# A change to a kernel

A Trainium2 kernel in raw Bass. Each change is traced through the code before it is run; then its result is given, and at the end why.

## The inputs

From the reference program:

~~~python
D_MODEL = 1024
BATCH = 1
SEQ = 512
DEPTH = 1
DEC_BATCH = 8
DEC_SEQ = 8
PAST_LEN = 2048
PAGE_SIZE = 128
HEAD_DIM = 64
A_WINDOWS = (128, 512, 2048)
A_DILATIONS = (1, 4, 16)
A_GROUPS = 3
A_HEADS_PER_GROUP = 4
A_HEADS = A_GROUPS * A_HEADS_PER_GROUP
A_OUT = A_HEADS_PER_GROUP * HEAD_DIM
B_HEADS = 8
B_OUT = B_HEADS * HEAD_DIM
Q_BLOCK = 128
ROPE_THETA = 10000.0
RMS_EPS = 1e-6
FORGET_BIAS = 2.0
N_EXPERT_GROUPS = 4
EXPERTS_PER_GROUP = 8
INNER_TOP_K = 2
EXPERT_HIDDEN = 256
IN_SPLITS = (A_HEADS * HEAD_DIM, A_HEADS * HEAD_DIM, A_HEADS * HEAD_DIM, B_OUT, B_OUT, B_OUT, B_HEADS, D_MODEL, D_MODEL)
IN_WIDTH = sum(IN_SPLITS)
kernel_name = 'hybrid_dilated_fox_hmoe_step'
~~~

The reference program's inputs, by name, type and shape:

~~~text
x_prompt: float32 [1, 512, 1024]
x_sample: float32 [8, 8, 1024]
cache_a1_kv: float32 [1, 8, 128, 2, 4, 64]
cache_a2_kv: float32 [1, 8, 512, 2, 4, 64]
cache_a3_kv: float32 [1, 8, 2048, 2, 4, 64]
cache_b_k: float32 [1, 160, 128, 8, 64]
cache_b_v: float32 [1, 160, 128, 8, 64]
cache_b_logf: float32 [1, 160, 128, 8]
page_table: int32 [8, 16]
c_prompt: float32 [1, 1024]
c_sample: float32 [8, 1024]
w_ada: float32 [1, 1024, 6144]
b_ada: float32 [1, 6144]
g_pre_mix: float32 [1, 1024]
g_post_mix: float32 [1, 1024]
g_pre_ffn: float32 [1, 1024]
g_post_ffn: float32 [1, 1024]
w_in: float32 [1, 1024, 5896]
b_f: float32 [1, 8]
w_pa: float32 [1, 256, 1024]
w_pb: float32 [1, 512, 1024]
w_o: float32 [1, 1024, 1024]
w_router_group: float32 [1, 1024, 4]
b_router_group: float32 [1, 4]
w_router_expert: float32 [1, 4, 1024, 8]
b_router_expert: float32 [1, 4, 8]
w_exp_gate: float32 [1, 4, 8, 1024, 256]
w_exp_up: float32 [1, 4, 8, 1024, 256]
w_exp_down: float32 [1, 4, 8, 256, 1024]
~~~

## The kernel

This version passes the check below. Parts that the changes do not touch are left out, as marked.

~~~python
import numpy as np
import concourse.bass as bass
from concourse import mybir
from concourse.alu_op_type import AluOpType as ALU
from contextlib import ExitStack
F32 = mybir.dt.float32
I32 = mybir.dt.int32
U32 = mybir.dt.uint32
ACT = mybir.ActivationFunctionType
AX = mybir.AxisListType.X
ds = bass.ds
P = 128
D = 1024
KD = D // P
SEQ, NSEQ, DEC = 512, 8, 8
NS = NSEQ * DEC
NT = SEQ + NS
HALF_D = D // 2
TILES = SEQ // P + 1
ROWS = [P] * (TILES - 1) + [NS]
PAST, PAGE = 2048, 128
PAGES = PAST // PAGE
POOL = 5 * NSEQ * PAGES // 4
HD = 64
GROUPS, AH, BH = 3, 4, 8
AW, BW = GROUPS * AH * HD, BH * HD
QA, KA, VA = 0, AW, 2 * AW
QB, KB, VB = 3 * AW, 3 * AW + BW, 3 * AW + 2 * BW
FL = 3 * AW + 3 * BW
QKV = FL + BH
CH = 8
CW = QKV // CH
ADA = 6 * D // 512
ADA_A = 4
# ... lines 35 to 43 left out
OVER = NT * TOPK // SLOTS
BLOCKS = EXPERTS + OVER
EXPERT_W = (2 * HID * D + HID * D) // P
GATE_UP, DOWN = slice(0, 2 * HID * D // P), slice(2 * HID * D // P, EXPERT_W)
W_SLOTS = 4
RING = 6
KV_RING = 6
RING_AT = VA + AH * HD
# ... lines 52 to 58 stand in the diff
    def __call__(self, ins):
        self.n += 1
        ins.then_inc(self.sem, 1)
        self.eng.wait_ge(self.sem, self.loop + self.n)
class Memory:
    def slot(self, u):
        return self.w[:, u * EXPERT_W:(u + 1) * EXPERT_W]
    def weights(self, b):
        return (self.slot(0), self.slot(2), self.slot(3), self.slot(1), self.turned[:, 0:EXPERT_W],
                self.mods[:, :, :].rearrange("p a n -> p (a n)"))[b % RING]
def build(nc, I, O):
    with ExitStack() as ctx:
        m = Memory()
        m.sb = lambda name, shape, dt=F32: ctx.enter_context(nc.sbuf_tensor(name, shape, dt))
# ... lines 73 to 80 left out
        m.hT = m.turned[:, 0:KD * NT].rearrange("p (k n) -> p k n", n=NT)
        prompt_o = m.turned[:, KD * NT:KD * NT + 6 * SEQ].rearrange("p (k n) -> p k n", n=SEQ)
        sample_o = m.turned[:, KD * NT + 6 * SEQ:].rearrange("p (k n) -> p k n", n=NS)
        m.oaT, m.obT, m.oaS, m.obS = prompt_o[:, 0:2, :], prompt_o[:, 2:6, :], sample_o[:, 0:2, :], sample_o[:, 2:6, :]
        m.in_mods = m.mods[:, :, :].rearrange("p a n -> p (a n)")
        m.ring = [m.qkv[:, i, RING_AT:RING_AT + GRANULE] for i in RING_TILES] + [m.in_mods[:, 2 * GRANULE:3 * GRANULE]]
        m.low = [m.qkv[:, i, 0:RING_AT] for i in range(TILES)]
        m.sc = m.spare[:, 0:2 * (PAST + NS)]
        m.sg = m.spare[:, 2 * (PAST + NS):2 * (PAST + NS) + 2 * KD * NS].rearrange("p (c b n) -> p c b n", b=2, n=NS)
        m.banks = [ctx.enter_context(nc.psum_tensor(f"bank{b}", [P, 512], F32)) for b in range(8)]
        m.h2 = nc.dram_tensor("h2", (NT, D), F32, kind="Internal").ap()
        m.y = nc.dram_tensor("y", (2 * TOPK * NT, D // 2), F32, kind="Internal").ap()
        m.terms = nc.dram_tensor("terms", (1 + NSEQ, 4 * D), F32, kind="Internal").ap()
# ... lines 94 to 100 left out
        m.wp_in, m.wo_in = [ctx.enter_context(nc.semaphore(n)) for n in ("w_p", "w_o")]
# ... lines 102 to 118 left out
        m.w_in = [ctx.enter_context(nc.semaphore(f"w_expert_in{u}")) for u in range(RING)]
# ... lines 120 to 131 left out
def constants():
# ... lines 133 to 136 left out
    pos[SEQ:NT] = PAST + np.tile(np.arange(DEC), NSEQ)
# ... lines 138 to 167 left out
    before = ((pg // PAGES == col // PAGES) & (pg < col)).astype(np.float32)
# ... lines 169 to 191 left out
def parts(i, width):
# ... lines 193 to 195 left out
def window_keys_in(eng, I, slot, arrived, u, g):
    name, t, t0 = window_of(g)
    n = min(t, 2)
    src = I[name][4 * u:4 * u + 4].rearrange("s (i c t) n -> (s i) t c n", c=4, t=t)[:, t0:t0 + n, :, 0:AH * HD]
    for x in range(n):
        dst = slot[:, x * 4 * AH * HD:(x + 1) * 4 * AH * HD].rearrange("p (c n) -> p c n", c=4)
        eng.dma_start(dst, src[:, x]).then_inc(arrived, 16)
def window_values_in(eng, I, slot, arrived, u, g):
    name, t, t0 = window_of(g)
    n = min(t, 2)
    for j in range(4):
        src = I[name][4 * u + j].rearrange("(p t) n -> p t n", t=t)[:, t0:t0 + n, AH * HD:2 * AH * HD]
        dst = slot[:, j * n * AH * HD:(j + 1) * n * AH * HD].rearrange("p (t n) -> p t n", t=n)
        eng.dma_start(dst, src).then_inc(arrived, 16)
def prompt_rows(O, m, g, part):
    keep, col = min(WIN[g], SEQ) // P, (KA, VA)[part]
    src = m.qkv[:, 4 - keep:4, col + g * AH * HD:col + (g + 1) * AH * HD]
# ... lines 213 to 217 left out
def ada_in(sp, I, m, x):
    g, k = x // KD, x % KD
    src = I["w_ada"][ADA_A + 4 * g:ADA_A + 4 * g + 4].rearrange("c p (k n) -> p c k n", k=KD)[:, :, k, :]
    sp.dma_start(m.ada_w[:, x % 2], src).then_inc(m.ada_in[x % 2], 16)
def phase_a(nc, I, O, m):
    with ExitStack() as ctx:
        sb = lambda name, shape, dt=F32: ctx.enter_context(nc.sbuf_tensor(name, shape, dt))
        used = []
        def sem(name):
            used.append(ctx.enter_context(nc.semaphore("a_" + name)))
            return used[-1]
        RING = 2
# ... lines 230 to 273 left out
        HALF = KD // 2
# ... lines 275 to 277 left out
        T, MODT = lambda i, b: m.banks[2 * (i % 2) + b], m.banks[6]
        @block.sync
        def _(sp):
            sp.dma_start(ct[:], I["cond"]).then_inc(cond, 16)
            for i in range(TILES):
                src = I["x_prompt"][i * P:(i + 1) * P, :] if i < last else I["x_sample"]
# ... lines 284 to 287 left out
            def piece(n):
                f, j = n // 4, n % 4
                src = I["w_ada"][0:ADA_A].rearrange("(t f) p (k n) -> p f t k n", f=2, k=KD)[:, f, :, 2 * j:2 * j + 2, :]
                sp.dma_start(piece_buf[n], src).then_inc(piece_in[SPOT[n]], 16)
            def half_chunk(f):
                cols = slice(HALF * CW * f, HALF * CW * (f + 1))
# ... lines 294 to 340 left out
        def _(pe):
# ... lines 342 to 350 left out
            def turn_mod(f):
# ... lines 352 to 354 left out
                for q in range(2):
                    at = slice(256 * f + q * P, 256 * f + (q + 1) * P)
# ... lines 357 to 526 left out
        def _(dve):
# ... lines 528 to 555 left out
            for f in range(2):
# ... lines 557 to 559 left out
                cols = MODT[:, 256 * f:256 * f + 256].rearrange("p (q s r) -> p q s r", q=2, s=4)
                nc.vector.tensor_copy(shT[:, HALF * f:HALF * f + HALF, :].rearrange("p (s q) r -> p q s r", q=2), cols[:, :, 0:2, 0:1 + NSEQ]).then_inc(cols_ok, 1)
                for s in range(2):
                    at = slice(HALF * f + 2 * s, HALF * f + 2 * s + 2)
# ... lines 564 to 638 left out
def phase_b(nc, I, O, m):
    with ExitStack() as ctx:
        sb = lambda name, shape, dt=F32: ctx.enter_context(nc.sbuf_tensor(name, shape, dt))
        def sem(name):
            m.finished.append(ctx.enter_context(nc.semaphore("b_" + name)))
            return m.finished[-1]
# ... lines 645 to 672 left out
        both = sb("bias_or_qk", [P, BH * SEQ + 4 * SEQ])
# ... lines 674 to 686 left out
        S = lambda e, b: m.banks[2 * (e % 2) + b]
# ... lines 688 to 713 left out
        def turned_to(kind, p, g, a):
            if kind == "b":
                return qk_b[:, p % 2, a, :], lambda bank: bank[:, :]
            dst = qk_a[:, p, 2 * g + a, :]
# ... lines 718 to 777 left out
        def _(pe):
# ... lines 779 to 785 left out
            def scores(e, n):
# ... lines 787 to 790 left out
                rows = lambda b: slice(64 * b, 64 * b + 64)
# ... lines 792 to 889 left out
        def _(act):
            def turn(kind, p, g):
# ... lines 892 to 894 left out
                dst, src = turned_to(kind, p, g, 0)
# ... lines 896 to 915 left out
            def outputs(n):
# ... lines 917 to 920 left out
                elif kind == "a":
# ... lines 922 to 925 left out
                    for b in range(2):
                        nc.scalar.activation(nat[n % 2][:, HD * b:HD * (b + 1)], OUT[:, HD * b:HD * (b + 1)], ACT.Copy,
                                             scale=den[:, 1, n, b:b + 1]).then_inc(nat_out, 1)
# ... lines 929 to 941 left out
        def _(dve):
            V = nc.vector
            def turn(kind, p, g):
# ... lines 945 to 947 left out
                dst, src = turned_to(kind, p, g, 1)
                V.tensor_copy(dst, src(S(at_front[turns[x]], 1))).then_inc(turn_d, 1)
# ... lines 950 to 1011 left out
            V.transpose(m.own_b[0:NS, 1], m.qkv[0:NS, 4, KB:KB + BW].rearrange("p (f j) -> p f j", j=32)).then_inc(own_t, 1)
            V.tensor_copy(m.vn[:, AW:AW + BW], m.qkv[0:NS, 4, VB:VB + BW]).then_inc(own_d, 1)
# ... lines 1014 to 1032 left out
def phase_c(nc, I, O, m):
    UNITS = [("a", 0), ("a", 1), ("b", 0), ("b", 1)]
    COUNT = [7, 7, PAGES, PAGES]
    STEPS = [(u, part, g) for u in range(len(UNITS)) for part in "kv" for g in range(COUNT[u])]
    N = len(STEPS)
    at = {x: n for n, x in enumerate(STEPS)}
# ... lines 1039 to 1041 left out
    AT = 13
    kind = lambda u: UNITS[u][0]
    own = lambda u: UNITS[u][1]
    TAIL, TAIL_SLOTS = 12, (4, 5, 0)
    slot_of = [n % KV_RING if n < N - TAIL else TAIL_SLOTS[(n - N + TAIL) % 3] for n in range(N)]
    before = [max((x for x in range(n) if slot_of[x] == slot_of[n]), default=None) for n in range(N)]
# ... lines 1048 to 1087 left out
    by_act = lambda x: uses[x][0] == "probs"
    act_num, dve_num = {}, {}
# ... lines 1090 to 1108 stand in the diff
        kt = m.in_mods[:, 0:2 * GRANULE].rearrange("p (u n) -> p u n", u=2)
        pt = sb("prob_t", [P, 2, 2, 4, 16, DEC])
# ... lines 1111 to 1113 left out
        mask_b, mask_a, own_head, fold_b, fold_a, to_b, to_a, one_seq = (consts[:, lo:hi] for lo, hi in zip(cuts[:-1], cuts[1:]))
        mask_b = mask_b.rearrange("p (u r) -> p u r", u=2)
        mask_a = mask_a.rearrange("p (u r) -> p u r", u=2)
        to_b = to_b.rearrange("p (h r) -> p h r", h=2)
# ... lines 1118 to 1124 stand in the diff
        dn = sb("denom", [P, 2, 2])
        one = sb("shares_of", [P, 2, 4])
# ... lines 1127 to 1139 stand in the diff
        cum = m.sc[:, 2048 + PAGE * BH:2048 + 2 * PAGE * BH].rearrange("p (h k) -> p h k", k=PAGE)
        early = bias[:].rearrange("p a n -> p (a n)")
        page_c = early[:, 0:PAGE + 2 * NS]
        pgt, seqof, tri8 = page_c[:, 0:PAGE], page_c[:, PAGE:PAGE + NS], page_c[0:NS, PAGE + NS:PAGE + 2 * NS]
# ... lines 1144 to 1148 left out
        ccum = nc.dram_tensor("c_past", (2, BH, 4, PAST), F32, kind="Internal").ap()
        page_in = [sem(f"page_in{x}") for x in range(KV_RING)]
# ... lines 1151 to 1162 stand in the diff
        S = lambda x: m.banks[x % 2]
        PB = lambda x: m.banks[2 + x % 2]
        GATE, BOTH = m.banks[4], m.banks[5]
# ... lines 1166 to 1181 left out
        def _(sp):
            ids = sorted(x.num for x in m.finished)
            assert ids == list(range(ids[0], ids[-1] + 1))
            sp.sem_clear(range(ids[0], ids[-1] + 1))
            def window(n):
# ... lines 1187 to 1198 stand in the diff
                if x >= 2:
                    sp.wait_ge(s_out, chunk_at[(u, 2 * (x - 2) + 1)] + 1)
                elif own(u):
                    sp.wait_ge(s_out, chunk_at[(u - 1, 2 * (x + 2) + 1)] + 1)
                for h in range(2):
# ... lines 1204 to 1225 stand in the diff
                        if t == (first + 4 * (x - 1) + 1 if x >= 2 else first - 4):
                            past_bias(u, x)
                if t == 13:
                    sp.wait_ge(terms, 3)
                    for j in range(4):
# ... lines 1231 to 1237 stand in the diff
            slots = EXPERT_W // D
            by_slot = m.slot(1).rearrange("p (k n) -> p k n", n=D)
            sp.wait_ge(v_used, v_num[N - 7] + 1)
            sp.dma_start(by_slot[:, 0:3, :], w_o[:, 0:3, :]).then_inc(m.wo_in, 16)
# ... lines 1242 to 1249 stand in the diff
            nc.gpsimd.memset(ones, 1.0).then_inc(ones_ok, 1)
            pool.wait_ge(pcol_in, 16)
            pool.indirect_dma_start(out=lf, out_offset=None, in_=I["cache_b_logf"],
                                    in_offset=bass.IndirectOffsetOnAxis(ap=pt_col[:, 0:1], axis=0)).then_inc(lf_in, 16)
            pool.dma_start(page_c, I["page_consts"]).then_inc(page_c_in, 16)
# ... lines 1255 to 1270 stand in the diff
            pool.wait_ge(v_used, len(v_num))
        @block.tensor
        def _(pe):
            def score(n):
# ... lines 1275 to 1277 left out
                bank, cols = S(x), kt[:, k_num[n] % 2, :]
# ... lines 1279 to 1313 left out
            def probs(x):
# ... lines 1315 to 1325 left out
                elif y < 8:
                    pe.wait_ge(ex, 2 + 2 * own(u) + y % 2 + 1)
                    for z in range(4):
                        lo = 512 * (y // 2)
                        rows = sc_b[:, y % 2, lo:lo + 512].rearrange("p (k c) -> p c k", c=4)[:, z]
# ... lines 1331 to 1335 left out
            def weigh(n):
# ... lines 1337 to 1341 left out
                if kind(u) == "a":
                    pe.wait_ge(p_act, act_num[use_of[("probs", u, g // 2)]] + 1)
                    cols = pt[:, g // 2 % 2, 0]
# ... lines 1345 to 1382 left out
            def fold(x):
# ... lines 1384 to 1389 left out
                else:
                    for z in range(4):
                        for s in range(4):
                            lo = 32 * z + DEC * s
                            mm = nc.tensor.matmul(PB(x)[:, lo:lo + DEC], osb[:, s, (z % 2) * P:(z % 2 + 1) * P],
# ... lines 1395 to 1403 left out
                    mm = nc.tensor.matmul(PB(x)[:, P + h * NS:P + (h + 1) * NS], totx[:, h, :], seqof, start=False, stop=True)
                mm.then_inc(p_done, 1)
# ... lines 1406 to 1431 stand in the diff
                for x in piece_at.get(t, []):
                    piece(*x)
# ... lines 1434 to 1440 left out
        def _(act):
            copy = lambda o, i: nc.scalar.activation(o, i, ACT.Copy)
            def copy_probs(x):
# ... lines 1444 to 1446 left out
                if kind(u) == "a" and y < 3:
                    if y >= 2 or u:
                        done = at[(u, "v", 2 * (y - 2) + 1)] if y >= 2 else at[(u - 1, "v", 6)]
                        act.wait_ge(v_used, v_num[done] + 1)
                    ins = copy(pt[:, y % 2, 0], by_seq(slice(0, P), 4))
                elif kind(u) == "a":
                    act.wait_ge(v_used, v_num[at[(u, "v", 3)]] + 1)
                    copy(pt[:, 1, 0, :, 0:4, :], by_seq(slice(0, P), 1))
                    ins = copy(pt_new[:], PB(x)[0:NS, P:4 * P].rearrange("p (c s q) -> p s c q", s=4, q=DEC))
                elif y < 8:
                    done = at[(u, "v", 4 * (y // 2 - 2) + 3)] if y >= 4 else at[(u - 1, "v", COUNT[u - 1] - 1)]
                    act.wait_ge(v_used, v_num[done] + 1)
                    ins = copy(pt[:, y // 2 % 2, y % 2], by_seq(slice(0, P), 4))
                else:
# ... lines 1461 to 1473 stand in the diff
                    act.wait_ge(mx, e + 1)
                    rows = sc_a[:, 0:AT * P + GROUPS * NS] if kind(u) == "a" else sc_b[:, h, :]
                    nc.scalar.activation(rows, rows, ACT.Exp, bias=nm[:, h:h + 1], accum_out=dn[:, h, 0:1]).then_inc(ex, 1)
            nc.scalar.preload_act_table_set("exp_and_others")
            for t in range(N + 1):
                for x in piece_at.get(t, []):
                    if x in sums:
                        gates(*x)
# ... lines 1482 to 1484 left out
                if t == 11:
                    act.wait_ge(pre, BH + 4)
                    for s in range(NSEQ):
                        act.dma_start(ccum[s // 4, :, s % 4, :].rearrange("h (g k) -> g h k", k=PAGE),
                                      lf[s * PAGES:(s + 1) * PAGES, :].rearrange("p (h k) -> p h k", k=PAGE)).then_inc(ccum_out, 16)
                for x in use_at.get((t, "after"), []):
                    if by_act(x):
                        copy_probs(x)
                if t + 1 < N and STEPS[t][1] == "k" and STEPS[t + 1][1] == "v":
# ... lines 1494 to 1500 stand in the diff
            act.wait_ge(ccum_out, 16 * NSEQ)
        @block.vector
        def _(dve):
            V = nc.vector
            def turn(n):
# ... lines 1506 to 1511 left out
                cols = kt[:, k_num[n] % 2, 0:f * ts * P].rearrange("p (f t i c) -> p t c f i", f=f, t=ts, c=4)
                rows = m.ring[slot_of[n]][:, 0:f * ts * P].rearrange("p (t c f j) -> p t c f j", t=ts, c=4, f=f)
# ... lines 1514 to 1518 left out
            def add_bias(u, c):
# ... lines 1520 to 1522 left out
                else:
                    dve.wait_ge(scored, k_num[at[(u, "k", min(2 * c + 1, COUNT[u] - 1))]] + 1)
                if c == 0 and u:
                    dve.wait_ge(p_done, max(n for n, y in enumerate(uses) if y[:2] == ("probs", u - 1)) + 1)
                if kind(u) == "a":
                    cols = slice(512 * c, 512 * c + (512 if c < 3 else P))
# ... lines 1529 to 1563 left out
            def out_rows(u):
                dve.wait_ge(p_dve, dve_num[use_of[("shares", u, 0)]] + 1)
                dve.wait_ge(v_used, v_num[at[(u, "v", COUNT[u] - 1)]] + 1)
# ... lines 1567 to 1602 left out
            def scaled_terms():
                dve.wait_ge(gain_in, 16 * 6)
                for lo, hi, a, plus in ((0, 64, 1, 0.0), (0, 64, 2, 1.0), (64, 128, 2, 0.0)):
                    rows = m.mod[lo:hi, a, :]
                    V.scalar_tensor_tensor(rows, rows, plus, gains[lo:hi, a - 1, :], ALU.add, ALU.mult).then_inc(terms, 1)
# ... lines 1608 to 1627 stand in the diff
                    if x[0] == "out":
# ... lines 1629 to 1652 left out
def phase_d(nc, I, O, m):
    with ExitStack() as ctx:
        sb = lambda name, shape, dt=F32: ctx.enter_context(nc.sbuf_tensor(name, shape, dt))
        sem = lambda name: ctx.enter_context(nc.semaphore("d_" + name))
        LW = NG + EXPERTS
        KEEP = EXPERT_W // D
        MORE = -(-NT // SLOTS) - 1
        LAST = TILES - 1
# ... lines 1661 to 1667 stand in the diff
        mixT = m.hT
        row = sb("mix_row", [P, D])
# ... lines 1670 to 1674 left out
        ss = sb("sums", [P, TILES, 8])
# ... lines 1676 to 1722 left out
        wp_in, wo_in = m.wp_in, m.wo_in
        x_in, con_in, term_in, rank_in = [sem(n) for n in ("rows", "const", "terms", "rank_consts")]
        h2_out = [sem(f"h2_out{b}") for b in range(2)]
        y_pe, y_out, mixed = [sem(n) for n in ("merge", "merge_read", "mixed")]
# ... lines 1727 to 1741 left out
        S, X = sems("main_", BUF), sems("more_", 1)
# ... lines 1743 to 1763 left out
        def gather(pool, s, p, at):
            pool.indirect_dma_start(out=m.hrow[part(p), p % 2, :], out_offset=None, in_=m.h2, in_offset=bass.IndirectOffsetOnAxis(ap=at, axis=0),
                                    bounds_check=NT - 1, oob_is_err=False).then_inc(s[f"gathered{p}"], 16)
        def scatter(pool, s, p, at):
            pool.indirect_dma_start(out=m.y, out_offset=bass.IndirectOffsetOnAxis(ap=at, axis=0), in_=y[:, p, :], in_offset=None,
                                    bounds_check=2 * TOPK * NT - 1, oob_is_err=False).then_inc(s[f"stored{p}"], 16)
# ... lines 1770 to 1848 left out
        def _(sp):
            def weights_in(e, b, half, arrived):
                sp.dma_start(m.weights(b)[:, half], e[:, half]).then_inc(arrived, 16)
            def expert_in(b):
                sp.dma_start(m.weights(b)[:, GATE_UP], I["w_exp"][b][:, GATE_UP]).then_inc(m.w_in[b], 16)
                sp.dma_start(m.weights(b)[:, DOWN], I["w_exp"][b][:, DOWN]).then_inc(m.down_in[b], 16)
            ids = sorted(x.num for x in m.sums_done)
            assert ids == list(range(ids[0], ids[-1] + 1))
            sp.sem_clear(range(ids[0], ids[-1] + 1))
# ... lines 1858 to 1861 left out
            sp.dma_start(m.mp[:].rearrange("p a n -> p (a n)"), m.terms[0, 0:3 * D].partition_broadcast(P)).then_inc(term_in, 16)
            for s in range(NSEQ):
                for h in range(2):
                    own = slice(h * NS + s * DEC, h * NS + (s + 1) * DEC)
                    src = m.terms[1 + s, 0:3 * D].rearrange("(a h n) -> h a n", a=3, h=2)[h]
                    sp.dma_start(m.ms[own], src.partition_broadcast(DEC)).then_inc(term_in, 16)
            sp.dma_start(wr[:].rearrange("p a n -> p (a n)"), I["w_r"]).then_inc(con_in, 16)
            sp.dma_start(br[:], I["b_r"].partition_broadcast(P)).then_inc(con_in, 16)
            for dst, name in ((iota, "iota"), (tok, "row_numbers"), (none, "no_row"), (later, "over_ids")):
                sp.dma_start(dst[:], I[name]).then_inc(con_in, 16)
# ... lines 1872 to 1875 left out
            sp.wait_ge(mixed, 2)
# ... lines 1877 to 1901 left out
            first = owner(slice(0, 1))
# ... lines 1903 to 1909 left out
            sp.dma_start(m.mp[:, 0, :], m.terms[0, 3 * D:4 * D].partition_broadcast(P)).then_inc(gate2_in, 16)
            for s in range(NSEQ):
                for h in range(2):
                    own = slice(h * NS + s * DEC, h * NS + (s + 1) * DEC)
                    src = m.terms[1 + s, 3 * D + h * HALF_D:3 * D + (h + 1) * HALF_D]
                    sp.dma_start(m.ms[own, 0, :], src.partition_broadcast(DEC)).then_inc(gate2_in, 16)
# ... lines 1916 to 1924 left out
            for h, (r, _) in enumerate(row_halves()):
                sp.dma_start(got[r, :, LAST, 0:HALF_D], by_half[h, SEQ:NT]).then_inc(picked_in[LAST], 16)
# ... lines 1927 to 1937 left out
            sp.wait_ge(m.s_keep, 16 * GROUPS * NSEQ)
        @block.tensor
        def _(pe):
            def mix(i, h, lo=0, hi=KD):
# ... lines 1942 to 1949 left out
            def mix_last():
                pe.wait_ge(mixed, 2)
# ... lines 1952 to 1987 left out
                    mm = nc.tensor.matmul(m.banks[2][0:ROWS[i], 0:LW], h2T[:, i % 2, k, 0:ROWS[i]], wr[:, k, :], start=k == 0, stop=k == KD - 1)
                mm.then_inc(lg_pe, 1)
# ... lines 1990 to 2002 stand in the diff
                mix(1, h)
            pe.wait_ge(con_in, 16 * CONST)
            strict, ones = rankc[:, 0:P], rankc[:, P:2 * P]
            def ranks(i, *pairs):
                for j, (consts, rows) in enumerate(pairs):
                    mm = nc.tensor.matmul(ranked(i), consts, rows, start=j == 0, stop=j == len(pairs) - 1)
                return mm
            def table(lo, hi, at, width, start=True, stop=True):
                for i in range(lo, hi):
# ... lines 2012 to 2071 left out
        def _(act):
            own = Link(act, act_own)
            def squares_of(i):
                if i == LAST:
                    act.wait_ge(wo_pe, 2 * LAST + len(LEFT))
                    act.wait_ge(filled, 3)
                    nc.scalar.activation(junk[:, 0:512], m.banks[4][:, :], ACT.Square, scale=1.0 / 32, accum_out=m.halves[:, 0, 0:1]).then_inc(pair_in, 1)
                    act.wait_ge(pair_out, 1)
                    own(nc.scalar.activation(ss[:, i, 3:4], m.banks[5][:, 0:1], ACT.Ln, bias=eps2[:, :]))
                    nc.scalar.activation(ss[:, i, 4:5], ss[:, i, 3:4], ACT.Exp, scale=-0.5).then_inc(rs, 1)
                    return
                rows = slice(0, ROWS[i])
# ... lines 2084 to 2089 left out
                nc.scalar.activation(ss[rows, i, 4:5], ss[rows, i, 3:4], ACT.Exp, scale=-0.5).then_inc(rs, 1)
            def squares_of_sum(i):
# ... lines 2092 to 2101 left out
                nc.scalar.activation(ss[:, i, 7:8], ss[:, i, 6:7], ACT.Exp, scale=-0.5).then_inc(rs, 1)
# ... lines 2103 to 2111 left out
            def softmaxes(batch, tiles):
                act.wait_ge(ex_in, 2 * batch + 1)
                nc.scalar.activation(z[:, tiles, :], z[:, tiles, :], ACT.Exp).then_inc(ex_out, 1)
                act.wait_ge(ex_in, 2 * batch + 2)
                nc.scalar.activation(f[:, 1, tiles], f[:, 0, tiles], ACT.Exp).then_inc(ex_out, 1)
# ... lines 2117 to 2157 left out
            def weighted(n):
# ... lines 2159 to 2161 left out
                nc.scalar.activation(got[:, 0, i, c], got[:, 0, i, c], ACT.Copy, scale=m.wt[:, i, 0:1]).then_inc(weighed, 1)
# ... lines 2163 to 2229 left out
        def _(dve):
# ... lines 2231 to 2249 left out
            def residual(i):
                rows = slice(0, ROWS[i])
# ... lines 2252 to 2280 left out
            def logits(i):
                rows = slice(0, ROWS[i])
# ... lines 2283 to 2338 left out
            def slots(lo, hi, n):
                T, wide = slice(lo, hi), hi - lo
                dve.wait_ge(rank_pe, n)
                dve.wait_ge(x_ok, LAST if hi < TILES else TILES)
# ... lines 2343 to 2354 left out
            rank, e, at0, q, blk, slot = (g[:, k, :, :] for k in range(6))
            flat = lambda x: x.rearrange("p c i -> p (c i)")
            def table_out(rows, places, at, width, n):
                dve.wait_ge(tab_pe, n)
                V.tensor_scalar(rows, m.banks[7][0:SLOTS, at:at + width], NO_ROW, None, ALU.add)
                V.tensor_scalar(places, m.banks[7][:, at + width:at + 2 * width], no_place[:], None, ALU.add).then_inc(tab_ok, 1)
# ... lines 2361 to 2446 left out
            dve.wait_ge(gate2_in, 16 * (1 + 2 * NSEQ))
# ... lines 2448 to 2469 left out
def kernel(**inputs):
    import concourse.bacc as bacc
    from concourse.bass_utils import run_bass_kernel_spmd as run
    a = {k: np.asarray(v) for k, v in inputs.items()}
    c = np.ascontiguousarray
    def tiles(w, parts):
# ... lines 2476 to 2487 stand in the diff
    down = wed.reshape(EXPERTS, HID // P, P, D).transpose(0, 2, 1, 3).reshape(EXPERTS, P, -1)
    ins = {
        "x_prompt": a["x_prompt"][0], "x_sample": a["x_sample"].reshape(NS, D),
# ... lines 2491 to 2508 stand in the diff
    }
    KVW = 2 * AH * HD
    outs = {
        "y_prompt": (SEQ, D), "y_sample": (NS, D),
        **{f"a{g + 1}_prompt": (min(WIN[g], SEQ), KVW) for g in range(GROUPS)},
        **{f"a{g + 1}_sample": (NSEQ, BUFROWS[g], KVW) for g in range(GROUPS)},
        "bk_prompt": (SEQ, BW), "bk_sample": (NS, BW), "bv_prompt": (SEQ, BW), "bv_sample": (NS, BW),
        "blogf_prompt": (SEQ, BH), "blogf_sample": (NS, BH),
    }
    nc = bacc.Bacc("TRN2", target_bir_lowering=False, num_devices=1)
    arrays, I, O = {}, {}, {}
    for name, arr in ins.items():
        arrays["in_" + name] = arr = c(arr)
        I[name] = nc.dram_tensor("in_" + name, arr.shape, mybir.dt.from_np(arr.dtype), kind="ExternalInput").ap()
    for name, shape in outs.items():
# ... lines 2524 to 2537 left out
~~~

## The check

Each version is built for the chip and then run in the instruction-level simulator with its race detector on. The run must end, and the outputs must be finite and agree with the reference within bounds. A version can fail by a data race, a semaphore race, a deadlock, NaN or inf, wrong values, a read of memory that it has not written, or a refusal by the build. The simulator fills memory that was never written with NaN and refuses most reads of bytes that still belong to an earlier tile. The race detector takes semaphore waits and drains, with what follows from them, as order. Queue order serves between TensorE's matmuls and transposes, except in the row-tile case below; on another engine it does not order a compute instruction's write after an earlier compute instruction's read, whatever the distance. It also counts as data races, when nothing orders them, two engines on one PSUM bank and 32-partition quadrant, reads included; two matmuls from different row tiles of one tiling mode into one bank and quadrant; and two Pool instructions in which different Q7 cores both read or both write the same 16 partitions, the cores being counted from each operand's start partition. A wait on an engine's compute instruction covers its earlier compute instructions. Most reads of SBUF or PSUM bytes last written under another tensor's name are refused, padding included.

## Change 1, to the kernel above

~~~diff
--- before.py
+++ after.py
@@ -52,7 +52,6 @@
 RING_TILES = (4, 0, 1, 2, 3)
 GRANULE = 2048
 QF, BF = AW // 32, BW // 32
-MIX_W = 2 * KD * P + 6 * P
 class Link:
     def __init__(self, eng, sem):
         self.eng, self.sem, self.n, self.loop = eng, sem, 0, 0
@@ -1090,19 +1089,25 @@
     for x in range(len(uses)):
         (act_num if by_act(x) else dve_num)[x] = len(act_num) if by_act(x) else len(dve_num)
     use_of = {x: n for n, x in enumerate(uses)}
+    PAIRS = KD // 2
     pieces = []
-    for c in range(KD):
-        for h in range(2):
-            pieces += [("gate", c, h, b, k0) for b in range(2) for k0 in (0, 4)] + [("out", c, h, 0, 0)]
-        pieces.append(("sample", c, 0, 0, 0))
+    for p in range(PAIRS):
+        parts = [(c, h) for c in (2 * p, 2 * p + 1) for h in range(2)]
+        for c, h in parts:
+            pieces += [("gate", c, h, 0, 0), ("gate", c, h, 0, 4)]
+        pieces.append(("sample", 2 * p, 0, 0, 0))
+        for c, h in parts:
+            pieces += [("gate", c, h, 1, 0), ("gate", c, h, 1, 4), ("out", c, h, 0, 0)]
+        pieces.append(("sample", 2 * p, 0, 1, 0))
     FIRST, END = 3, 80
     piece_at = {}
     for n, x in enumerate(pieces):
         piece_at.setdefault(FIRST + n * (END - FIRST) // len(pieces), []).append(x)
+    step_of = {x: t for t, xs in piece_at.items() for x in xs}
     items = [x[1:3] for x in pieces if x[0] == "out"]
-    sums = [x for x in pieces if x[0] == "sample" or (x[0] == "gate" and x[3:] == (1, 4))]
-    sum_of = {(x[0], *x[1:3]): n for n, x in enumerate(sums)}
-    chunk_end = {c: max(t for t, xs in piece_at.items() if any(x[1] == c for x in xs)) for c in range(KD)}
+    sums = [x for x in pieces if x[0] == "sample" or (x[0] == "gate" and x[4] == 4)]
+    sum_of = {x[0:4]: n for n, x in enumerate(sums)}
+    sums_by = lambda p, b: sum_of[("sample", 2 * p, 0, b)] + 1
     with ExitStack() as ctx:
         sb = lambda name, shape, dt=F32: ctx.enter_context(nc.sbuf_tensor(name, shape, dt))
         sem = lambda name: ctx.enter_context(nc.semaphore("c_" + name))
@@ -1118,7 +1123,7 @@
         new_bias = sb("new_bias", [P, 2, 2, NS])
         bias = sb("bias", [P, 4, 512])
         kept = sb("mixed", [P, 2, 512])
-        pg_k, pg_v = sb("key_pages", [P, 2 * PAGES], I32), sb("value_pages", [P, 4 * NSEQ], I32)
+        key_rows, value_rows = sb("key_rows", [P, 2 * PAGES], I32), sb("value_rows", [P, 4 * NSEQ], I32)
         run_id, pt_col = sb("run_ids", [P, 1], I32), sb("pages_col", [P, 1], I32)
         mx9 = sb("chunk_max", [P, 2, 9])
         nm = sb("neg_max", [P, 2])
@@ -1127,13 +1132,14 @@
         share = sb("shares", [P, 4])
         wmask = m.low[4][:, 0:AT * P]
         osb = m.own_b[:, :, :, :].rearrange("p a f q -> p (a f q)").rearrange("p (s n) -> p s n", s=4)
+        page_ids = osb[:, 0, 0:NSEQ * PAGES].bitcast(I32)
         sc_a = m.sc
         sc_b = m.sc.rearrange("p (h n) -> p h n", h=2)
-        buf = [m.low[2 * b] for b in range(2)], [m.low[2 * b + 1] for b in range(2)]
-        gate_w = [[even[:, 0:KD * P].rearrange("p (k n) -> p k n", n=P), odd[:, 0:KD * P].rearrange("p (k n) -> p k n", n=P)]
-                  for even, odd in zip(*buf)]
-        wp = [even[:, KD * P:].rearrange("p (k n) -> p k n", n=P) for even in buf[0]]
-        th, tm = m.low[1][:, KD * P:KD * P + 512], m.low[3][:, KD * P:KD * P + 512]
+        slices = [m.low[i][:, 256 * x:256 * (x + 1)] for i in range(4) for x in range(7)]
+        gate_w = [slices[0:8], slices[8:16]]
+        wp_a, wp_b = slices[16:18], slices[18:22]
+        th_a = {x: slices[22 + x] for x in range(4)}
+        th_b = slices[26:28]
         flat_wa = m.wa[:].rearrange("p u f q -> p (u f q)")
         mix = [kept[:, 0], kept[:, 1], *(flat_wa[:, 512 * x:512 * (x + 1)] for x in range(3)), *(m.low[4][:, 512 * x:512 * (x + 1)] for x in range(3))]
         lf = m.sc[:, 2048:2048 + PAGE * BH]
@@ -1151,12 +1157,12 @@
         arrived = lambda n: (page_in if kind(STEPS[n][0]) == "b" else m.kv_in)[slot_of[n]]
         pages_in, pcol_in, con_in, page_c_in, lf_in, ccum_out = [sem(n) for n in ("pages", "pages_col", "const", "page_const", "logf", "ccum")]
         bias_in = [sem(f"bias{x}") for x in range(4)]
-        gate_in = [sem(f"gate_w{x}") for x in range(2)]
+        gate_in, wp_in = [sem(f"gate_w{b}") for b in range(2)], sem("merge_w")
         gain_in, terms, terms_out = sem("gains"), sem("terms"), sem("terms_out")
         turned, scored, new_scored, s_out = [sem(n) for n in ("keys_turned", "scored", "new_scored", "score_out")]
         mx, ex, rd, shares_of, share_ok, v_used, o_out = [sem(n) for n in ("max", "exp", "recip", "shares_of", "share_ok", "v_used", "o_out")]
         p_done, p_act, p_dve = sem("pair_bank_filled"), sem("pair_bank_act"), sem("pair_bank_dve")
-        gate_pe, out_pe, th_ok, tm_ok, mixed, moved = [sem(n) for n in ("gate_sums", "out_sums", "tanh", "gated", "mixed", "mix_moved")]
+        gate_pe, out_pe, th_ok, gated, mixed, moved = [sem(n) for n in ("gate_sums", "out_sums", "tanh", "gated", "mixed", "mix_moved")]
         ones_ok, scan, lasts, off_ok, pre, idx_ok = [sem(n) for n in ("ones", "scan", "last_keys", "offsets", "prefix", "indices")]
         m.sums_done = [ones_ok, scan, lasts, off_ok, pre, idx_ok]
         block = ctx.enter_context(nc.Block(no_gpsimd_drain=True))
@@ -1187,12 +1193,22 @@
                 u, part, g = STEPS[n]
                 slot_free(sp, n)
                 (window_keys_in if part == "k" else window_values_in)(sp, I, m.ring[slot_of[n]], arrived(n), own(u), g)
-            def gate_weights(c):
-                if c >= 2:
-                    sp.wait_ge(out_pe, 2 * (c - 2) + 2)
-                    sp.wait_ge(gate_pe, 3 * (c - 2) + 3)
-                sp.dma_start(buf[0][c % 2], I["w_gate_mix"][c][:, 0:RING_AT]).then_inc(gate_in[c % 2], 16)
-                sp.dma_start(buf[1][c % 2][:, 0:KD * P], I["w_gate_mix"][c][:, RING_AT:MIX_W]).then_inc(gate_in[c % 2], 16)
+            def gate_weights(p, b):
+                if p:
+                    sp.wait_ge(gate_pe, sums_by(p - 1, b))
+                src = I["w_gates"][2 * b + p // 2].rearrange("p (k n) -> p k n", k=KD)[:, :, (p % 2) * 256:(p % 2 + 1) * 256]
+                for lo, hi in ((0, 7), (7, 8)) if b == 0 else ((0, 6), (6, 8)):
+                    dst = m.low[(8 * b + lo) // 7][:, (8 * b + lo) % 7 * 256:((8 * b + lo) % 7 + hi - lo) * 256]
+                    sp.dma_start(dst.rearrange("p (k n) -> p k n", n=256), src[:, lo:hi, :]).then_inc(gate_in[b], 16)
+            def merge_weights(p):
+                if p:
+                    sp.wait_ge(out_pe, 4 * p)
+                cols = slice(256 * p, 256 * (p + 1))
+                for name, lo, hi in (("w_pa", 16, 18), ("w_pb", 18, 21), ("w_pb", 21, 22)):
+                    dst = m.low[lo // 7][:, lo % 7 * 256:(lo % 7 + hi - lo) * 256].rearrange("p (k n) -> p k n", n=256)
+                    first = lo - 16 if name == "w_pa" else lo - 18
+                    src = I[name].rearrange("p (k n) -> p k n", n=D)[:, first:first + hi - lo, cols]
+                    sp.dma_start(dst, src).then_inc(wp_in, 16)
             def past_bias(u, x):
                 if (own(u), x) == (0, 0):
                     sp.wait_ge(ccum_out, 16 * NSEQ)
@@ -1204,22 +1220,26 @@
                     src = ccum[own(u), 4 * h:4 * h + 4, :, 512 * x:512 * (x + 1)].rearrange("h s k -> (h s) k")
                     b = 2 * (x % 2) + h
                     sp.dma_start(bias[:, b, :], src.unsqueeze(1).to_broadcast([16, DEC, 512])).then_inc(bias_in[b], 16)
-            sp.dma_start(pt_col[:], I["page_list"]).then_inc(pcol_in, 16)
+            sp.dma_start(pt_col[:], I["page_table"].rearrange("a n -> n a")).then_inc(pcol_in, 16)
             window(KV_RING - 1)
-            gate_weights(0)
+            gate_weights(0, 0)
             for j in range(4):
                 sp.dma_start(wmask[32 * j:32 * j + 32, :], I["mask_window"]).then_inc(con_in, 16)
             sp.dma_start(consts[:], I["sample_consts"]).then_inc(con_in, 16)
-            gate_weights(1)
-            for dst, name in ((pg_k, "key_pages"), (pg_v, "value_pages"), (run_id, "run_ids")):
-                sp.dma_start(dst[:], I[name]).then_inc(pages_in, 16)
+            gate_weights(0, 1)
+            merge_weights(0)
+            sp.dma_start(page_ids, I["page_table"].rearrange("a n -> (a n)").partition_broadcast(P)).then_inc(pages_in, 16)
+            sp.dma_start(run_id[:], I["run_ids"]).then_inc(pages_in, 16)
             for t in range(N):
                 n = t + KV_RING - 1
                 if KV_RING <= n < N and kind(STEPS[n][0]) == "a":
                     window(n)
-                for c in range(2, KD):
-                    if t == chunk_end[c - 2] + 1:
-                        gate_weights(c)
+                for p in range(1, PAIRS):
+                    for b in range(2):
+                        if t == step_of[("sample", 2 * p - 2, 0, b, 0)] + 1:
+                            gate_weights(p, b)
+                    if t == step_of[("out", 2 * p - 1, 1, 0, 0)] + 1:
+                        merge_weights(p)
                 for u in (2, 3):
                     first = at[(u, "k", 0)]
                     for x in range(4):
@@ -1231,7 +1251,7 @@
                         sp.dma_start(m.terms.rearrange("r (a j n) -> r a j n", a=2, j=4)[:, :, j, :],
                                      m.mod[32 * j:32 * j + 1 + NSEQ, 1:3, :]).then_inc(terms_out, 16)
             sp.wait_ge(mixed, 2 * KD)
-            sp.wait_ge(gate_pe, 3 * KD)
+            sp.wait_ge(gate_pe, len(sums))
             sp.wait_ge(v_used, max(v_num[n] for n in v_num if slot_of[n] in (1, 2, 3)) + 1)
             sp.wait_ge(turned, len(k_num))
             w_o = I["w_o"].rearrange("p (k n) -> p k n", n=D)
@@ -1242,8 +1262,8 @@
             sp.dma_start(by_slot[:, 3:slots, :], w_o[:, 3:slots, :]).then_inc(m.wo_in, 16)
             rest = m.turned[:, KD * NT:KD * NT + (KD - slots) * D].rearrange("p (k n) -> p k n", n=D)
             sp.dma_start(rest, w_o[:, slots:KD, :]).then_inc(m.wo_in, 16)
-            sp.dma_start(m.slot(0).rearrange("p (c n) -> p c n", c=KD),
-                         I["w_gate_mix"][:, :, KD * P:RING_AT].rearrange("c p n -> p c n")).then_inc(m.wp_in, 16)
+            sp.dma_start(m.slot(0)[:, 0:2 * D], I["w_pa"]).then_inc(m.wp_in, 16)
+            sp.dma_start(m.slot(0)[:, 2 * D:6 * D], I["w_pb"]).then_inc(m.wp_in, 16)
             sp.wait_ge(terms_out, 64)
         @block.gpsimd
         def _(pool):
@@ -1255,16 +1275,17 @@
             for j, a, name, half in ((0, 0, "g_post_mix", 0), (1, 0, "g_post_mix", 1), (0, 1, "g_pre_ffn", 0), (1, 1, "g_pre_ffn", 1),
                                      (2, 1, "g_post_ffn", 0), (3, 1, "g_post_ffn", 1)):
                 pool.dma_start(gains[32 * j:32 * j + 32, a, :], I[name][512 * half:512 * half + 512].partition_broadcast(32)).then_inc(gain_in, 16)
-            pool.wait_ge(idx_ok, 2)
+            pool.wait_ge(idx_ok, 8)
+            by_run = lambda name: I[name].rearrange("a (i c) n -> (a i) (c n)", c=4)
             for n, (u, part, g) in enumerate(STEPS):
                 if kind(u) == "a":
                     continue
                 slot_free(pool, n)
                 if part == "k":
-                    rows, src = pg_k[:, PAGES * own(u) + g:PAGES * own(u) + g + 1], I["cache_b_k"]
+                    rows, src = key_rows[:, PAGES * own(u) + g:PAGES * own(u) + g + 1], by_run("cache_b_k")
                 else:
                     x = 4 * (4 * own(u) + g % 4) + g // 4
-                    rows, src = pg_v[:, x:x + 1], I["cache_b_v"]
+                    rows, src = value_rows[:, x:x + 1], by_run("cache_b_v")
                 pool.indirect_dma_start(out=m.ring[slot_of[n]], out_offset=None, in_=src,
                                         in_offset=bass.IndirectOffsetOnAxis(ap=rows, axis=0)).then_inc(arrived(n), 16)
             pool.wait_ge(lf_in, 16)
@@ -1406,26 +1427,33 @@
             def piece(what, c, h, b, k0):
                 if what == "out":
                     i = items.index((c, h))
-                    pe.wait_ge(tm_ok, i)
+                    pe.wait_ge(wp_in, 48 * (c // 2 + 1))
+                    pe.wait_ge(gated, 2 * i)
+                    cols, tokens = slice(c % 2 * P, (c % 2 + 1) * P), slice(256 * h, 256 * h + 256)
                     for k in range(2):
-                        nc.tensor.matmul(BOTH[:, 0:256], wp[c % 2][:, 4 + k, :], m.oaT[:, k, 256 * h:256 * h + 256], start=k == 0, stop=k == 1)
+                        nc.tensor.matmul(BOTH[:, 0:256], wp_a[k][:, cols], m.oaT[:, k, tokens], start=k == 0, stop=k == 1)
                     for k in range(4):
-                        mm = nc.tensor.matmul(BOTH[:, 256:512], wp[c % 2][:, k, :], m.obT[:, k, 256 * h:256 * h + 256], start=k == 0, stop=k == 3)
+                        mm = nc.tensor.matmul(BOTH[:, 256:512], wp_b[k][:, cols], m.obT[:, k, tokens], start=k == 0, stop=k == 3)
                     mm.then_inc(out_pe, 1)
                     return
-                pe.wait_ge(gate_in[c % 2], 32 * (c // 2 + 1))
+                pe.wait_ge(gate_in[b], 32 * (c // 2 + 1))
                 if what == "sample":
-                    pe.wait_ge(th_ok, sum_of[("sample", c, 0)])
-                    for b in range(2):
+                    n = sum_of[("sample", c, h, b)]
+                    if n >= 2:
+                        pe.wait_ge(th_ok, n - 1)
+                    for j in range(2):
+                        at = n % 2 * 256 + j * NS
                         for k in range(KD):
-                            mm = nc.tensor.matmul(GATE[:, b * NS:(b + 1) * NS], gate_w[c % 2][b][:, k, :], m.hT[:, k, SEQ:NT], start=k == 0, stop=k == KD - 1)
+                            mm = nc.tensor.matmul(GATE[:, at:at + NS], gate_w[b][k][:, j * P:(j + 1) * P], m.hT[:, k, SEQ:NT], start=k == 0, stop=k == KD - 1)
                     mm.then_inc(gate_pe, 1)
                     return
-                pe.wait_ge(th_ok, sum_of[("gate", c, h)])
+                n = sum_of[("gate", c, h, b)]
+                if k0 == 0 and n >= 2:
+                    pe.wait_ge(th_ok, n - 1)
                 for k in range(k0, k0 + 4):
-                    mm = nc.tensor.matmul(GATE[:, 256 * b:256 * b + 256], gate_w[c % 2][b][:, k, :], m.hT[:, k, 256 * h:256 * h + 256],
-                                          start=k == 0, stop=k == KD - 1)
-                if (b, k0) == (1, 4):
+                    mm = nc.tensor.matmul(GATE[:, n % 2 * 256:(n % 2 + 1) * 256], gate_w[b][k][:, c % 2 * P:(c % 2 + 1) * P],
+                                          m.hT[:, k, 256 * h:256 * h + 256], start=k == 0, stop=k == KD - 1)
+                if k0 == 4:
                     mm.then_inc(gate_pe, 1)
             use_pe = {"probs": probs, "shares": shares, "fold": fold, "totals": totals}
             for t in range(N + 1):
@@ -1461,13 +1489,18 @@
                     ins = copy(pt_new[:, :, 0:8, :], by_seq(slice(0, NS), 2))
                 ins.then_inc(p_act, 1)
             def gates(what, c, h, b, k0):
-                n = sum_of[(what, c, h)]
+                n = sum_of[(what, c, h, b)]
                 act.wait_ge(gate_pe, n + 1)
+                at = n % 2 * 256
                 if what == "sample":
-                    nc.scalar.activation(m.sg[:, c], GATE[:, 0:2 * NS].rearrange("p (b n) -> p b n", b=2), ACT.Tanh, scale=0.5).then_inc(th_ok, 1)
-                else:
-                    act.wait_ge(tm_ok, items.index((c, h)))
-                    nc.scalar.activation(th, GATE[:, :], ACT.Tanh, scale=0.5).then_inc(th_ok, 1)
+                    nc.scalar.activation(m.sg[:, c:c + 2, b, :], GATE[:, at:at + 2 * NS].rearrange("p (c n) -> p c n", c=2), ACT.Tanh, scale=0.5).then_inc(th_ok, 1)
+                    return
+                i = items.index((c, h))
+                if b == 0 and i >= 4:
+                    act.wait_ge(mixed, i - 3)
+                elif b and i >= 2:
+                    act.wait_ge(mixed, i - 1)
+                nc.scalar.activation(th_b[i % 2] if b else th_a[i % 4], GATE[:, at:at + 256], ACT.Tanh, scale=0.5).then_inc(th_ok, 1)
             def exps(u):
                 for h in range(1 if kind(u) == "a" else 2):
                     e = u if kind(u) == "a" else 2 + 2 * own(u) + h
@@ -1494,7 +1527,7 @@
                     exps(STEPS[t][0])
                 if t == max(piece_at) + 2:
                     act.wait_ge(mixed, 2 * KD)
-                    act.wait_ge(gate_pe, 3 * KD)
+                    act.wait_ge(gate_pe, len(sums))
                     for c in range(KD):
                         copy(m.hT[:, c, 0:SEQ], mix[c]).then_inc(moved, 1)
             act.wait_ge(moved, KD)
@@ -1608,20 +1641,22 @@
             def mixing(c, h):
                 i = items.index((c, h))
                 dve.wait_ge(out_pe, i + 1)
-                dve.wait_ge(th_ok, sum_of[("gate", c, h)] + 1)
-                if i:
-                    dve.wait_ge(mixed, i)
+                dve.wait_ge(th_ok, sum_of[("gate", c, h, 1)] + 1)
                 if c in (2, 5) and h == 0:
                     dve.wait_ge(scored, k_num[at[(1, "k", 6)]] + 1)
                     dve.wait_ge(s_out, chunk_at[(1, 3)] + 1)
-                V.scalar_tensor_tensor(tm, th, 1.0, BOTH[:, :], ALU.add, ALU.mult).then_inc(tm_ok, 1)
-                dve.wait_ge(tm_ok, i + 1)
-                V.tensor_tensor(mix[c][:, 256 * h:256 * h + 256], tm[:, 0:256], tm[:, 256:512], ALU.add).then_inc(mixed, 1)
+                for b, th in enumerate((th_a[i % 4], th_b[i % 2])):
+                    V.scalar_tensor_tensor(th, th, 1.0, BOTH[:, 256 * b:256 * (b + 1)], ALU.add, ALU.mult).then_inc(gated, 1)
+                dve.wait_ge(gated, 2 * i + 2)
+                V.tensor_tensor(mix[c][:, 256 * h:256 * h + 256], th_a[i % 4], th_b[i % 2], ALU.add).then_inc(mixed, 1)
             use_dve = {"shares": shares, "fold": out_cols, "totals": past_sums}
             turn(0)
-            dve.wait_ge(pages_in, 16 * 3)
-            for pages in (pg_k, pg_v):
-                V.tensor_scalar(pages[:], pages[:], 32.0, run_id[:, 0:1], ALU.mult, ALU.add).then_inc(idx_ok, 1)
+            dve.wait_ge(pages_in, 16 * 2)
+            for j in range(4):
+                rows = slice(32 * j, 32 * j + 32)
+                for dst, ids in ((key_rows, page_ids[rows].rearrange("p (u s g) -> p u s g", u=2, s=4)[:, :, j, :]),
+                                 (value_rows, page_ids[rows].rearrange("p (s x g) -> p s x g", s=NSEQ, x=4)[:, :, :, j])):
+                    V.tensor_scalar(dst[rows].rearrange("p (a b) -> p a b", a=ids.shape[1]), ids, 32.0, run_id[rows, 0:1], ALU.mult, ALU.add).then_inc(idx_ok, 1)
             dve.wait_ge(con_in, 16 * 5)
             for t in range(N + 1):
                 for x in piece_at.get(t, []):
@@ -1661,7 +1696,7 @@
         MAIN = EXPERTS + 1
         BUF = 4
         NO_ROW, NO_PLACE = 8191.0, 16384.0
-        wp = m.slot(0).rearrange("p (c n) -> p c n", c=KD)
+        wp = m.slot(0).rearrange("p (k n) -> p k n", n=D)
         wo_first = m.slot(1).rearrange("p (k n) -> p k n", n=D)
         wo_rest = m.turned[:, KD * NT:KD * NT + (KD - KEEP) * D].rearrange("p (k n) -> p k n", n=D)
         tmp = m.spare[:, 0:2 * 4 * 2 * NS].rearrange("p (u n) -> p u n", u=2)
@@ -1990,13 +2025,13 @@
             pe.wait_ge(wo_in, 16 * 3)
             for h in range(2):
                 mix(0, h)
-            pe.wait_ge(wp_in, 16)
+            pe.wait_ge(wp_in, 32)
             for c in range(KD):
-                at = c % 4 * 2 * NS
+                at, cols = c % 4 * 2 * NS, slice(c * P, (c + 1) * P)
                 for k in range(2):
-                    nc.tensor.matmul(m.banks[c // 4][:, at:at + NS], wp[:, c, (4 + k) * P:(5 + k) * P], m.oaS[:, k, :], start=k == 0, stop=k == 1)
+                    nc.tensor.matmul(m.banks[c // 4][:, at:at + NS], wp[:, k, cols], m.oaS[:, k, :], start=k == 0, stop=k == 1)
                 for k in range(4):
-                    mm = nc.tensor.matmul(m.banks[c // 4][:, at + NS:at + 2 * NS], wp[:, c, k * P:(k + 1) * P], m.obS[:, k, :], start=k == 0, stop=k == 3)
+                    mm = nc.tensor.matmul(m.banks[c // 4][:, at + NS:at + 2 * NS], wp[:, 2 + k, cols], m.obS[:, k, :], start=k == 0, stop=k == 3)
                 if c % 4 == 3:
                     mm.then_inc(y_pe, 1)
             for h in range(2):
@@ -2476,12 +2511,10 @@
         k, n = w.shape
         w = w.reshape(k // P, P, parts, n // parts)
         return c(w.transpose(2, 1, 0, 3)).reshape(parts, P, -1)
-    pages = a["page_table"].astype(np.int32)
     cond = np.zeros((32, D), np.float32)
     cond[0], cond[1:1 + NSEQ] = a["c_prompt"][0], a["c_sample"]
     w_in = a["w_in"][0]
     gates = w_in[:, QKV:]
-    by_chunk = lambda w: w.reshape(-1, P, KD, P).transpose(2, 1, 0, 3).reshape(KD, P, -1)
     weg, weu, wed = (a[n][0].reshape(EXPERTS, *a[n].shape[-2:]) for n in ("w_exp_gate", "w_exp_up", "w_exp_down"))
     gu = np.stack([weg.reshape(EXPERTS, KD, P, 2, HID // 2), weu.reshape(EXPERTS, KD, P, 2, HID // 2)], axis=4)
     gu = gu.transpose(0, 2, 1, 3, 4, 5).reshape(EXPERTS, P, -1)
@@ -2491,18 +2524,15 @@
         "cond": cond.reshape(32, KD, P).transpose(2, 1, 0),
         "w_ada": tiles(a["w_ada"][0], ADA),
         "b_ada": a["b_ada"][0].reshape(ADA // 4, 4, 512).transpose(1, 0, 2),
-        "w_qkv": tiles(w_in[:, :QKV], CH), "w_gate_mix": np.concatenate([by_chunk(w) for w in (gates[:, :D], a["w_pb"][0], a["w_pa"][0], gates[:, D:])], axis=2),
-        "b_f": a["b_f"][0],
+        "w_qkv": tiles(w_in[:, :QKV], CH), "w_gates": tiles(gates, 4), "b_f": a["b_f"][0],
         "g_pre_mix": a["g_pre_mix"][0], "g_post_mix": a["g_post_mix"][0],
         "g_pre_ffn": a["g_pre_ffn"][0], "g_post_ffn": a["g_post_ffn"][0],
-        "w_o": tiles(a["w_o"][0], 1)[0],
+        "w_pa": tiles(a["w_pa"][0], 1)[0], "w_pb": tiles(a["w_pb"][0], 1)[0], "w_o": tiles(a["w_o"][0], 1)[0],
         "w_r": tiles(np.concatenate([a["w_router_group"][0], a["w_router_expert"][0].transpose(1, 0, 2).reshape(D, EXPERTS)], axis=1), 1)[0],
         "b_r": np.concatenate([a["b_router_group"][0], a["b_router_expert"][0].reshape(-1)]),
         "w_exp": np.concatenate([gu, down], axis=2),
-        "page_list": pages.reshape(-1, 1),
-        "key_pages": np.repeat(pages.reshape(2, 4, PAGES).transpose(1, 0, 2).reshape(4, 2 * PAGES), 32, axis=0),
-        "value_pages": np.repeat(pages.reshape(NSEQ, 4, 4).transpose(2, 0, 1).reshape(4, 4 * NSEQ), 32, axis=0),
-        "cache_b_k": a["cache_b_k"][0].reshape(POOL * 32, 4 * BW), "cache_b_v": a["cache_b_v"][0].reshape(POOL * 32, 4 * BW),
+        "page_table": a["page_table"].reshape(1, -1).astype(np.int32),
+        "cache_b_k": a["cache_b_k"][0].reshape(POOL, PAGE, BW), "cache_b_v": a["cache_b_v"][0].reshape(POOL, PAGE, BW),
         "cache_b_logf": a["cache_b_logf"][0].reshape(POOL, PAGE * BH),
         **{f"cache_a{g + 1}": a[f"cache_a{g + 1}_kv"][0].reshape(NSEQ, BUFROWS[g], -1) for g in range(GROUPS)},
         **constants(),
~~~

### Trace

1. Hunks in order.
- `MIX_W` removed.
- `pieces` regrouped by pairs of chunks. `sums` now has one entry per (c, h, b) plus two "sample" entries per pair. `sum_of` is keyed on four fields. `step_of` and `sums_by` are new.
- `pg_k`/`pg_v` become `key_rows`/`value_rows`.
- `page_ids` aliases `osb` (`m.own_b`). `gate_w`, `wp_a`, `wp_b`, `th_a` and `th_b` are 256-wide slices of `m.low[0..3]`.
- Semaphores: `wp_in` is new, and `tm_ok` becomes `gated`.
- SP: new `gate_weights(p, b)` and `merge_weights(p)`, with their issue steps. `page_table` is loaded twice. The final `gate_pe` wait becomes `len(sums)`. There are two DMAs on `m.wp_in`.
- Pool: `idx_ok` 8 and the `by_run` views.
- PE `piece`: sums go to `GATE` (bank 4) at columns `n % 2 * 256`, and the `th_ok` wait becomes `n - 1`. `BOTH` (bank 5) waits on `gated`.
- ACT `gates`: reads half of `GATE` and waits on `mixed`.
- DVE `mixing` works in place on `th`, and there are eight index ops.
- Phase D: new `wp` layout, `wp_in` 32.
- Host: `w_gates`, `w_pa`, `w_pb`, `page_table`, new cache shapes.

2. Numbering of sums. Pair p contributes ten sums:
- n=10p..10p+3: gates with b=0
- n=10p+4: sample with b=0
- n=10p+5..10p+8: gates with b=1
- n=10p+9: sample with b=1

So `len(sums)` = 40, `sums_by(0,0)` = 5 and `sums_by(0,1)` = 10. Pieces per pair are 8+1+12+1 = 22, 88 in all. Piece j sits at t = 3 + j·77//88: j=0,1 at t=3, j=2 at t=4, j=3 at t=5, j=8 at t=10.

3. Bank 4: does anything keep PE's write of sum n apart from ACT's read of sum n−1?
- `GATE, BOTH = m.banks[4], m.banks[5]`, and each bank is `[P, 512]` F32. Columns 0:256 and 256:512 are therefore one 2 KiB bank.
- n=0: PE writes `GATE[:, 0:256]` for k=0..7 on 128 partitions and raises `gate_pe` to 1.
- ACT passes `act.wait_ge(gate_pe, n + 1)`, reads `GATE[:, 0:256]`, and raises `th_ok` to 1.
- n=1, piece ("gate",0,1,0,0): `if k0 == 0 and n >= 2` is false, so PE takes no `th_ok` wait. Its only printed wait is `gate_in[0] >= 32`, a DMA semaphore. PE writes `GATE[:, 256:512]` on all four quadrants.
- In the other direction, ACT's read of sum 0 waited only for `gate_pe >= 1`, which precedes the matmuls of sum 1. No wait in `piece` or `gates` orders the two accesses either way.
- n=2: PE waits `th_ok >= 1`, which covers the read of sum 0. ACT's read of sum 1 needs `th_ok >= 2` and stays unordered.
- Middle trip, n=20: the wait is 19, covering reads up to sum 18, while sum 19 is read from 256:384.
- Last trip, n=39: the wait is 38, while sum 38 is read from 0:256.
- The removed `pe.wait_ge(th_ok, sum_of[("gate", c, h)])` asked for n, that is, every earlier read. That line and the like wait in the sample piece kept the bank exclusive.
- The Trainium skill, page "PSUM — Partial Sum Buffer", states that two engines collide on the same bank and quadrant even at disjoint columns, and that guarding goes by bank. The check counts such a pair as a data race.

4. Could other PE work between the two pieces supply the order? The bodies of `score`, `weigh` and `probs` are partly left out. Such an order would need a PE wait on an ACT instruction issued after Tanh n−1, placed before the first piece of sum n.
- Some consecutive sums share a step, and then the printed loop `for x in piece_at.get(t, []): piece(*x)` puts nothing between them.
- j=8 is sample n=4 at t = 3+616//88 = 10. j=9 is the first piece of sum 5, at t = 3+693//88 = 10.
- Within step 10, PE finishes sum 4 into `GATE[:, 0:128]` and raises `gate_pe` to 5. It then waits `gate_in[1] >= 32` and `th_ok >= 4`, and writes `GATE[:, 256:512]`.
- `th_ok >= 4` covers reads 0..3. ACT's read of sum 4 is the fifth increment, and ACT starts it at `gate_pe >= 5`, just as PE proceeds.
- Here the printed lines alone show an unordered PE write and ACT read on bank 4. The race exists by t=10 at the latest.

5. Accumulation bits. `start=k == 0` clears the bits of the whole bank, but the pieces k0=0 and k0=4 of one sum are adjacent, so no other `GATE` group opens between them. In a sample piece, group j=0 completes before j=1 starts. The values are unharmed.

6. Weight slices. `RING_AT` = 1536+256 = 1792 = 7·256, which gives 28 slices.
- b=0: (0,7) fills `low[0]`, and (7,8) goes to `low[1][0:256]`, which is slice 7.
- b=1: slices 8..13 go to `low[1][256:1792]`, and slices 14..15 to `low[2][0:512]`.
- Merge weights: 16..17 at `low[2][512:1024]`, 18..20 at `[1024:1792]`, 21 at `low[3][0:256]`.
- Counts: two DMAs give 32 per pair on `gate_in[b]`, and three give 48 on `wp_in`. Both match the PE waits.
- Reloads wait for `gate_pe >= sums_by(p-1, b)` and `out_pe >= 4p`, which come after the consumer's wait on the earlier load.
- The source tile `2*b + p//2` with a 256-column offset selects gate columns 1024b+256p, as needed.

7. Bank 5 and `th`.
- PE item i waits `gated >= 2i`, which covers both DVE reads of item i−1.
- `th_a[i % 4]` is rewritten after `mixed >= i-3`, which covers item i−4. `th_b[i % 2]` is rewritten after `mixed >= i-1`, which covers item i−2.
- DVE's wait on the b=1 sum covers ACT's earlier b=0 write.
- For i=4, ACT needs `mixed >= 1`, and the pieces feeding it lie in pair 0, earlier on PE, so these waits form no cycle.

8. Page indices.
- `page_ids` lands in `m.own_b`, which `turn(0)` or `score` may still use. The lines that read `own_b` and write `osb` in phase C are left out, so that overlap is not decided here.
- The counts agree: two DMAs give 32 on `pages_in`, and eight ops give 8 on `idx_ok`.
- The key view picks sequence 4u+j, page g, and the value view picks page 4x+j of sequence s. The old host layout held page `4j+x` at row group j, column 4s+x (`transpose(2,0,1)` moves the last axis first). Rechecking: `reshape(NSEQ,4,4)[s,x,j]` is page 4x+j, so the last axis is j and the two layouts agree.

9. Phase D. `wp[:, k]` for k=0,1 is `w_pa` and 2..5 is `w_pb`, 6·1024 = `EXPERT_W` = 6144 columns in all. The wait of 32 matches two DMAs.

10. Weighing. The PE write against the ACT read on bank 4 is unordered in the printed lines, possibly from sum 1 and certainly at step 10, whatever the schedule. The `own_b` overlay is only a possible fault and rests on omitted lines; it could add a race or wrong values. No build refusal follows from the printed lines. The forecast is a PSUM bank conflict reported as a data race.

Verdict before the run: it fails with a data race (chance of passing: 4 in 100).

### Result

The version failed with a data race.

~~~text
PsumBankConflict: PSUM bank conflict (core 0): Activation READ(bank4) and the earlier PE WRITE(bank4) both use PSUM bank 4, partitions 0-31, and nothing orders them: the earlier instruction is PE instruction #1256 and engine Activation is only synchronized with PE instructions through #1245.
Prior Instruction I-3455 :  PE Matmult out=[dt.float32@bank4_set+256:[[512, 128], [1, 256]]] in=[dt.float32@turned_set+1408:[[8064, 128], [1, 256]], dt.float32@w_all_set+512:[[24576, 128], [1, 128]]] start_tensor_calc=False stop_tensor_calc=False tile_size=(128, 128) tile_position=(0, 0) 
Current Instruction I-5555 : ACT Activation wait:S[c_gate_sums]>=1 out=[dt.float32@w_all_set+11800:[[24576, 128], [1, 256]]] in=[dt.float32@bank4_set:[[512, 128], [1, 256]], 0, 0.5, 0] func=ActivationFunctionType.Tanh  update:S[c_tanh]++1
~~~

## Trying a fix

Step 3 found this. I-5555 is the Tanh of sum 0, waiting c_gate_sums>=1 and reading bank4_set from column 0; I-3455 belongs to sum 1, writing bank4_set+256 without a `th_ok` wait. A repair must order each sum after every earlier Tanh.

~~~diff
--- before.py
+++ after.py
@@ -1440,6 +1440,5 @@
                 if what == "sample":
                     n = sum_of[("sample", c, h, b)]
-                    if n >= 2:
-                        pe.wait_ge(th_ok, n - 1)
+                    pe.wait_ge(th_ok, n)
                     for j in range(2):
                         at = n % 2 * 256 + j * NS
@@ -1449,6 +1448,5 @@
                     return
                 n = sum_of[("gate", c, h, b)]
-                if k0 == 0 and n >= 2:
-                    pe.wait_ge(th_ok, n - 1)
+                pe.wait_ge(th_ok, n)
                 for k in range(k0, k0 + 4):
                     mm = nc.tensor.matmul(GATE[:, n % 2 * 256:(n % 2 + 1) * 256], gate_w[b][k][:, c % 2 * P:(c % 2 + 1) * P],
~~~

With `th_ok >= n`, PE opens sum n only after Tanh n−1 has left bank 4, in gate and sample pieces alike. The Tanh waits on `mixed` name items whose out pieces stand earlier on PE, so no cycle appears in the printed lines. No semaphore count or space changes. The main remaining risk is a hidden second fault: `page_ids` overlays `own_b`, and slice 27 overlays columns whose earlier uses are left out. Chance of passing: 77 in 100.

The patched version passed the check.

The run confirms the cure on the check; the patched version was not run on a chip. PE and ACT no longer overlap on the two halves of `GATE`, while regrouping and slices stay. The wait at `k0 == 4` repeats the one at `k0 == 0`. "A repair must order each sum after every earlier Tanh" is too strong: halves in separate banks would also avoid this conflict. No run tested either hunk alone.

## Why change 1 failed

The check's rule decides: two engines on one bank and quadrant need an order, whichever columns they touch, and the Trainium skill, page "PSUM — Partial Sum Buffer", agrees. Before the change, PE's wait for all earlier Tanh reads kept the bank exclusive.

On a chip (not run), overlapping accesses would raise `PSUM_COLLISION`, and colliding reads mostly return wrong data, by that page.

The trace in hindsight. The forecast before the first run was right, and step 3 decided it by naming the reported pair.

Step 4 left open whether omitted PE waits ordered that pair; the message shows they did not. Step 4 also named too narrow a source of order: a PE wait on another engine's instruction that itself comes after Tanh n−1 would serve as well. Its pair at t=10 is not the one in the message, and the patch's wait of 5 covers it.

Step 8 first gave the old value layout as page `4j+x`, which is wrong; its own recheck puts page 4x+j there. Its `own_b` overlay rested on left-out lines. The patched version keeps `page_ids` unchanged, and the check finds no fault there. Step 9's `EXPERT_W` = 6144 rested on the unprinted `HID`; with 256 it recounts as 3·256·1024/128.

To carry over. When a change double-buffers matmul sums in two PSUM regions and relaxes the PE wait from n to n−1, check whether the regions share a bank and quadrant. If they do, each write must still be ordered against the other engine's reads of either region, by its own wait or through other waits.
